# A change to a kernel

A Trainium2 kernel in raw Bass. Each change is traced through the code before it is run; then its result is given, and at the end why.

## The inputs

From the reference program:

~~~python
D_MODEL = 1024
BATCH = 1
SEQ = 1024
DEPTH = 1
SB_HEAD_DIM = 64
SB_WIDTH = D_MODEL // 4
SB_HEADS = SB_WIDTH // SB_HEAD_DIM
SB_BLOCK = 128
DN_HEAD_DIM = 128
DN_WIDTH = D_MODEL // 2
DN_HEADS = DN_WIDTH // DN_HEAD_DIM
DN_CONV = 4
DN_CHUNK = 64
HG_VAL_DIM = 64
HG_KEY_DIM = 64
HG_WIDTH = D_MODEL // 4
HG_HEADS = HG_WIDTH // HG_VAL_DIM
HG_KEY_WIDTH = HG_HEADS * HG_KEY_DIM
HG_CHUNK = 16
D_MIX = SB_WIDTH + DN_WIDTH + HG_WIDTH
SPLIT_SIZES = (SB_WIDTH, SB_WIDTH, SB_WIDTH,
               3 * DN_WIDTH, DN_WIDTH, DN_HEADS, DN_HEADS,
               HG_KEY_WIDTH, HG_KEY_WIDTH, HG_WIDTH, HG_WIDTH)
D_IN_PROJ = sum(SPLIT_SIZES)
D_FF = -(-8 * D_MODEL // (3 * 256)) * 256
EPS = 1e-6
kernel_name = "hybrid_sb_gdn_hgrn2_trunk"
_drawn_inputs = setup_inputs
def setup_inputs(seed: int = 0) -> dict:
    key = jax.random.key(seed)
    ks = jax.random.split(key, 20)
    f32 = jnp.float32
    def gain(k, shape):
        return 1.0 + 0.02 * jax.random.normal(k, shape, f32)
    dt = jnp.exp(jax.random.uniform(ks[6], (DEPTH, DN_HEADS), f32, math.log(1e-3), math.log(1e-1)))
    return {
        "x": jax.random.normal(ks[0], (BATCH, SEQ, D_MODEL), f32),
        "norm1": gain(ks[1], (DEPTH, D_MODEL)),
        "w_in": jax.random.normal(ks[2], (DEPTH, D_MODEL, D_IN_PROJ), f32) * D_MODEL ** -0.5,
        "sb_gain": gain(ks[3], (DEPTH, SB_HEAD_DIM)),
        "dn_conv": jax.random.normal(ks[4], (DEPTH, DN_CONV, 3 * DN_WIDTH), f32) * DN_CONV ** -0.5,
        "dn_a_log": jnp.log(jax.random.uniform(ks[5], (DEPTH, DN_HEADS), f32, 1.0, 16.0)),
        "dn_dt_bias": dt + jnp.log(-jnp.expm1(-dt)),
        "dn_gain": gain(ks[7], (DEPTH, DN_HEAD_DIM)),
        "hg_lb_logits": 0.1 * jax.random.normal(ks[8], (DEPTH, HG_KEY_WIDTH), f32),
        "hg_gain": gain(ks[9], (DEPTH, HG_VAL_DIM)),
        "w_out": jax.random.normal(ks[10], (DEPTH, D_MIX, D_MODEL), f32) * D_MIX ** -0.5,
        "norm2": gain(ks[11], (DEPTH, D_MODEL)),
        "w_gate": jax.random.normal(ks[12], (DEPTH, D_MODEL, D_FF), f32) * D_MODEL ** -0.5,
        "w_up": jax.random.normal(ks[13], (DEPTH, D_MODEL, D_FF), f32) * D_MODEL ** -0.5,
        "w_down": jax.random.normal(ks[14], (DEPTH, D_FF, D_MODEL), f32) * D_FF ** -0.5,
        "final_norm": gain(ks[15], (D_MODEL,)),
    }
def setup_inputs(seed=0):
    import zlib
    import numpy as np
    out = dict(_drawn_inputs(seed))
    spreads = {}
    factors = {'norm1': 3.024,
     'sb_gain': 5.097,
     'dn_gain': 7.365,
     'hg_gain': 8.0,
     'norm2': 4.456,
     'final_norm': 2.861}
    for name, (base, spread) in spreads.items():
        noise = np.random.default_rng([zlib.crc32(name.encode()), seed]).standard_normal(out[name].shape)
        drawn = base * np.exp(spread * noise) if base else spread * noise
        out[name] = __import__('jax').numpy.asarray(drawn.astype(out[name].dtype))
    for name, factor in factors.items():
        out[name] = (out[name] * factor).astype(out[name].dtype)
    return out
~~~

## The kernel

This version passes the check below. Parts that the changes do not touch are left out, as marked.

~~~python
import concourse.bass as bass
from concourse import mybir
from contextlib import ExitStack
F32 = mybir.dt.float32
F32R = mybir.dt.float32r
BF16 = mybir.dt.bfloat16
I32 = mybir.dt.int32
ALU = mybir.AluOpType
ACT = mybir.ActivationFunctionType
AX = mybir.AxisListType
ds = bass.ds
P = 128
HALF = 512
EPS = 1e-6
LEVELS = 7
def trunk_program(nc, a, out):
    T, D = a["x"].shape[1:]
    F = a["w_gate"].shape[2]
    NT, KT, NF = T // P, D // P, F // P
    SBH = 4
    SBD = a["sb_gain"].shape[1]
# ... lines 22 to 36 left out
    SLOTS = [dn[0], zz[0], dn[1], tile_of("plain", 0, C_HI, 1, I_AT), dn[2], tile_of("swish_chan", 0, C_HQ, 1, HQ_AT),
             dn[3], tile_of("chan", 0, C_HF, 1, HF_AT), dn[4], tile_of("gate", 0, C_HG, 1, G_AT), dn[5], zz[1]]
# ... lines 39 to 45 stand in the diff
    UNITS = []
    for hp in range(2):
        for q in range(NT):
            for at in range(0, (q + 1) * P, HALF):
                for hh in range(2):
                    UNITS.append((hp, q, hh, at, min((q + 1) * P - at, HALF)))
# ... lines 52 to 71 left out
    w_out = a["w_out"][0].rearrange("(k p) n -> p k n", p=P)
    w_gate = a["w_gate"][0].rearrange("(k p) n -> p k n", p=P)
# ... lines 74 to 77 left out
    with ExitStack() as ctx:
        sems = {}
# ... lines 80 to 83 left out
        act_h = sb("act_h", [P, KT, T], F32R)
        act_l = sb("act_l", [P, KT, T], F32R)
        w_h = sb("w_h", [P, 2, KT, P], F32R)
        w_l = sb("w_l", [P, 2, KT, P], F32R)
        with nc.sbuf_tensor("ff_wide", [P, 4, T], F32) as ff_wide:
            pass
        ff_h = sb("ff_h", [P, 2, T], F32R)
        ff_l = sb("ff_l", [P, 2, T], F32R)
        w_raw = sb("w_raw", [P, 2, KT, P])
        ident = sb("ident", [P, P])
# ... lines 94 to 108 left out
        g_all, beta, gc, rest, whole, eg, rk, d_all, vbs, neg_d, eps_q, r_sb = small.values()
# ... lines 110 to 117 left out
        with nc.sbuf_tensor("below", [P, 10 * D], F32), nc.sbuf_tensor("turns", [P, 3, 2, 4, HALF], F32R) as turns:
            pass
        area = sb("area", [P, AREA])
        def carver():
            at = [0]
            def used():
                return at[0]
            def carve(*shape):
                n = 1
                for s in shape:
                    n *= s
                v = area[:, at[0]:at[0] + n]
                at[0] += n
                assert at[0] <= AREA, (at[0] / 256)
                if len(shape) == 2:
                    v = v.rearrange("p (a b) -> p a b", b=shape[1])
                if len(shape) == 3:
                    v = v.rearrange("p (a b c) -> p a b c", b=shape[1], c=shape[2])
                return v
# ... lines 137 to 143 stand in the diff
        carve(NT, D)
        gs = carve(4, HALF)
        def high_low(n):
            v = carve(2 * 4, HALF).rearrange("p (z k) c -> p z k c", z=2)
            return turns[:, n, 0], turns[:, n, 1], v[:, 1], v
        T2, T3, T4 = (high_low(n) for n in range(3))
        w_diff = carve(4, P)
        raw_2 = carve(2 * KT, P).rearrange("p (f k) c -> p f k c", f=2)
        tmp_2 = carve(HALF)
        tmp_0, tmp_1 = gain_row[:, 0:HALF], gain_row[:, HALF:]
        xn_2 = ff_wide[:, 0:2, :]
# ... lines 155 to 160 stand in the diff
        final_row = gs[:, 0:2, :].rearrange("p a b -> p (a b)")
        last_junk = raw_2[:, 0, 0:4, :].rearrange("p k c -> p (k c)")
        carve, used = carver()
# ... lines 164 to 166 left out
        keep, take, att, wt = (carve(2, HALF) for _ in range(4))
# ... lines 168 to 177 left out
        carve, used = carver()
# ... lines 179 to 182 left out
        at = carve(2 * DNH, P).rearrange("p (z h) c -> p z h c", z=2)
# ... lines 184 to 201 left out
        banks = [ctx.enter_context(nc.psum_tensor(f"banks{i}", [P, 2, HALF], F32)) for i in range(4)]
        def bank(n):
            return banks[n // 2][:, n % 2, :]
        for name in ("consts", "gain_loaded", "small_loaded", "norm_ssq", "norm_ln", "norm_rstd", "norm_xn",
                     "norm_turned", "norm_h", "norm_l", "w_loaded0", "w_loaded1", "wh_ready", "wl_ready", "dense_done", "dense_evac",
                     "small_turned", "small_ready", "ab_low"):
            sem(name)
# ... lines 209 to 215 stand in the diff
        for name in """rows_loaded gains_loaded o_stored0 o_stored1 gr_loaded pa_loaded pb_loaded kt_loaded0 kt_loaded1 qt_loaded hin_loaded0 hin_loaded1
                gc_stored zeroed decay_dve decay_act decay_sums pre_act pre_dve
                x_done t_turned t_whole d_done ks_done qs_done h_p vn_done mt_done o_done su_done kdt_done hs_done kk_done kq_done ho_done m_turned
# ... lines 219 to 225 stand in the diff
        def absolute_value(e, dst, src):
            return e.tensor_scalar(dst.bitcast(I32), src.bitcast(I32), 0x7fffffff, None, ALU.bitwise_and)
        block = ctx.enter_context(nc.Block())
        def reach(e, name, count):
            if not isinstance(count, int) or count > 0:
                e.wait_ge(sems[name], count)
        def load_tile(e, w, b, src):
            reach(e, "wl_ready", w - 1)
            e.dma_start(w_raw[:, b, :, 0:NAB] if w == W_AB else w_raw[:, b], src).then_inc(sems[f"w_loaded{b}"], 16)
        def split_high(e, w, b, used=True):
            e.wait_ge(sems[f"w_loaded{b}"], 8 * (w - b) + 16)
            if used:
                reach(e, "dense_done", 2 * (w - 1) + (1 if w == 2 else 0))
            cols = slice(0, NAB if w == W_AB else P)
            e.activation(w_h[:, b, :, cols], w_raw[:, b, :, cols], ACT.Copy).then_inc(sems["wh_ready"], 1)
        def split_low(e, w, b):
            e.wait_ge(sems["wh_ready"], w + 1)
            if w == W_AB:
                e.tensor_tensor(w_h[:, b, :, NAB:2 * NAB], w_raw[:, b, :, 0:NAB], w_h[:, b, :, 0:NAB].bitcast(F32), ALU.subtract).then_inc(sems["wl_ready"], 1)
                return
            e.tensor_tensor(w_l[:, b], w_raw[:, b], w_h[:, b].bitcast(F32), ALU.subtract).then_inc(sems["wl_ready"], 1)
        def dense_part(e, w, b, th, dst, first, last):
            if first == 0:
                e.wait_ge(sems["wl_ready"], w + 1)
            cols = slice(th * HALF, (th + 1) * HALF)
            for k in range(first, last):
# ... lines 252 to 255 left out
                e.matmul(dst, w_h[:, b, k], act_h[:, k, cols], start=(k == 0), stop=False)
                e.matmul(dst, w_h[:, b, k], act_l[:, k, cols], start=False, stop=False)
                mm = e.matmul(dst, w_l[:, b, k], act_h[:, k, cols], start=False, stop=(k == KT - 1))
            if last == KT:
                mm.then_inc(sems["dense_done"], 1)
        def dense_half(e, w, b, th, dst):
            dense_part(e, w, b, th, dst, 0, KT)
        def norm_stats(e, which, n):
# ... lines 264 to 270 stand in the diff
        def norm_length(e, which, n):
            e.wait_ge(sems["norm_ssq"], which * NT + n + 1)
            e.activation(lnv[:, n:n + 1], ssq[:, n:n + 1], ACT.Ln, scale=1.0 / D, bias=eps_col[:, 0:1]).then_inc(sems["norm_ln"], 1)
            e.wait_ge(sems["norm_ln"], which * NT + n + 1)
            e.activation(rstd[:, n:n + 1], lnv[:, n:n + 1], ACT.Exp, scale=-0.5).then_inc(sems["norm_rstd"], 1)
        def norm_high(e, which, n):
            e.wait_ge(sems["norm_turned"], which * NT + n + 1)
            e.activation(act_h[:, :, n * P:(n + 1) * P], banks[n % 2][:, :, :].rearrange("p a (k c) -> p (a k) c", c=P),
                         ACT.Copy).then_inc(sems["norm_h"], 1)
# ... lines 280 to 291 left out
        def norm_scaled(e, which, n):
            e.wait_ge(sems["gain_loaded"], 16 * (which + 1))
            e.wait_ge(sems["norm_rstd"], which * NT + n + 1)
            reach(e, "norm_turned", which * NT + n - 1)
            e.scalar_tensor_tensor(out=(xn_2 if which else xn)[:, n % 2], in0=x_sb[:, n, :], scalar=rstd[:, n:n + 1], in1=gain_row[:, :],
                                   op0=ALU.mult, op1=ALU.mult).then_inc(sems["norm_xn"], 1)
        def norm_low(e, which, n):
            e.wait_ge(sems["norm_h"], which * NT + n + 1)
            e.tensor_tensor(act_l[:, :, n * P:(n + 1) * P], banks[n % 2][:, :, :].rearrange("p a (k c) -> p (a k) c", c=P),
                            act_h[:, :, n * P:(n + 1) * P].bitcast(F32), ALU.subtract).then_inc(sems["norm_l"], 1)
# ... lines 302 to 308 left out
        def norm_turn(e, which, n):
            b = n % 2
            e.wait_ge(sems["norm_xn"], which * NT + n + 1)
            reach(e, "norm_l", which * NT + n - 1)
            for k in range(KT):
                mm = e.transpose(banks[b][:, k // 4, (k % 4) * P:(k % 4 + 1) * P], (xn_2 if which else xn)[:, b, k * P:(k + 1) * P], ident[:, :])
            mm.then_inc(sems["norm_turned"], 1)
# ... lines 316 to 355 left out
        FIRST_ORDER = [(0, 0), (1, 0), (0, 1), (1, 1)] + [(w, th) for w in range(2, 7) for th in range(2)]
# ... lines 357 to 359 left out
        def first_pe(e):
# ... lines 361 to 371 left out
            for m in range(2, len(FIRST_ORDER)):
                w, th = FIRST_ORDER[m]
# ... lines 374 to 401 left out
                e.wait_ge(sems["dense_done"], m + 1)
# ... lines 403 to 418 left out
            e.memset(rem[:, :, 0:1], 1.0).then_inc(sems["k_zero"], 1)
            e.memset(raw[:, :, 0:3], 0.0).then_inc(sems["k_zero"], 1)
# ... lines 421 to 459 left out
        def decay_act(e, part):
# ... lines 461 to 471 left out
            e.activation(whole[:, :, :], rest[:, :, :], ACT.Exp).then_inc(sems["decay_act"], 1)
# ... lines 473 to 480 left out
        def before_mixer_act(e):
            e.wait_ge(sems["q_sq"], before(IS_Q, NH))
            e.wait_ge(sems["k_sq"], before(IS_K, NH))
            e.wait_ge(sems["o_sq"], nend)
# ... lines 485 to 490 left out
        def before_mixer_dve(e):
            e.wait_ge(sems["q_sq"], before(IS_Q, NH))
            e.wait_ge(sems["decay_act"], 7)
            e.wait_ge(sems["pre_act"], 5)
            e.tensor_scalar(eps_q[:, :, :], ssq_qk[:, 0], EPS, P * EPS, ALU.add, ALU.mult).then_inc(sems["pre_dve"], 1)
# ... lines 496 to 499 left out
                                   op0=ALU.mult, op1=ALU.mult).then_inc(sems["pre_dve"], 1)
# ... lines 501 to 514 stand in the diff
                e.wait_ge(sems["dense_evac"], 2 * W_P1 - 1 + th)
            elif BY_DVE[last]:
# ... lines 517 to 532 left out
        def lead_sync(e):
            def store_act(k):
                at = (Q_AT if IS_Q[k] else K_AT - DNH) + CHANNEL[k]
                reach(e, "act_ready", before(GATED, k + 1))
                e.dma_start(cm_dram[at, :, (k % 2) * HALF:(k % 2 + 1) * HALF], cact[:, k % 2, :]).then_inc(sems[f"act_stored{k % 2}"], 16)
            def store_forget(k):
                mix_taken(e, k)
                e.dma_start(cm_dram[HK_AT + k // 2 // NS, :, (k % 2) * HALF:(k % 2 + 1) * HALF], cs[:, k % 2, :]).then_inc(sems[f"hk_stored{k % 2}"], 16)
# ... lines 541 to 550 left out
            def store_tok(k):
# ... lines 552 to 554 left out
                e.dma_start(tm_dram[(k % 2) * HALF:(k % 2 + 1) * HALF, at:at + P]
                            .rearrange("(j p) c -> p j c", p=P), tm_stage[:, k % 2]).then_inc(sems[f"tm_stored{k % 2}"], 16)
            def store_out(k):
# ... lines 558 to 560 left out
                e.dma_start(tm_dram[q * P:(q + 1) * P, SB_AT + hp * P:SB_AT + (hp + 1) * P],
# ... lines 562 to 570 stand in the diff
                    store_forget(k - 2)
# ... lines 572 to 579 left out
        def mix_pe(e):
            e.wait_ge(sems["small_ready"], 6)
            e.wait_ge(sems["decay_dve"], 8)
            def scores(k):
                reach(e, "take_ready", k)
                for j in range(2):
                    hp, q, hh, at, n = UNITS[k + j]
                    rows = slice(hh * SBD, (hh + 1) * SBD)
# ... lines 588 to 613 left out
            def turn(k):
                reach(e, "tm_ready", before(TOKM, k))
                reach(e, "q_sq", before(IS_Q, k))
                if GATED[k]:
                    reach(e, "act_ready", before(GATED, k + 1))
                    src = cact[:, k % 2, :]
                else:
                    mix_taken(e, k)
                    src = raw[:, k // 2 % 2, 3 + (k % 2) * HALF:3 + (k % 2 + 1) * HALF]
                for j in range(4):
                    mm = e.transpose(TURN[:, j * P:(j + 1) * P], src[:, j * P:(j + 1) * P], ident[:, :])
                mm.then_inc(sems["tm_turned"], 1)
# ... lines 626 to 637 left out
        def mix_act(e):
            e.wait_ge(sems["k_zero"], 2)
# ... lines 640 to 643 left out
                e.wait_ge(sems["dense_done"], 2 * W_P1 + k + 1)
# ... lines 645 to 666 left out
            def weights(k):
# ... lines 668 to 670 left out
                e.activation(wt[:, k % 2, 0:n], AT[k % 2][:, 0:n], ACT.Copy).then_inc(sems["wt_ready"], 1)
# ... lines 672 to 676 left out
            def query_squares(k):
# ... lines 678 to 682 left out
                ins.then_inc(sems["q_sq"], 1)
            def key_squares(k):
# ... lines 685 to 690 left out
                ins.then_inc(sems["k_sq"], 1)
            def out_squares(k):
# ... lines 693 to 699 left out
                ins.then_inc(sems["o_sq"], 1)
            for k in range(NH + 5):
                if 1 <= k <= NH:
                    take_dense(k - 1)
                if 2 <= k < NH + 2:
# ... lines 705 to 711 stand in the diff
                if 3 <= k < NH + 3 and IS_Q[k - 3]:
# ... lines 713 to 717 left out
        def mostly_mixed(e):
            e.wait_ge(sems["cm_stored"], 16 * 4)
            for half in range(2):
                e.wait_ge(sems[f"tm_stored{half}"], 16 * (before(TOKM, NH - 2) // 2))
                e.wait_ge(sems[f"act_stored{half}"], 16 * ((before(IS_Q, NH) + before(IS_K, NH)) // 2))
                e.wait_ge(sems[f"hk_stored{half}"], 16 * (before(IS_F, NH) // 2))
# ... lines 724 to 728 left out
        def mixed_to_dram(e):
            e.wait_ge(sems["cm_stored"], 16 * 4)
            for half in range(2):
                e.wait_ge(sems[f"tm_stored{half}"], 16 * (ntok // 2))
                e.wait_ge(sems[f"o_stored{half}"], 16 * (nend // 2))
                e.wait_ge(sems[f"act_stored{half}"], 16 * ((before(IS_Q, NH) + before(IS_K, NH)) // 2))
                e.wait_ge(sems[f"hk_stored{half}"], 16 * (before(IS_F, NH) // 2))
            e.wait_ge(sems["gc_stored"], 16)
            e.wait_ge(sems["q_sq"], before(IS_Q, NH))
            e.wait_ge(sems["k_sq"], before(IS_K, NH))
            e.wait_ge(sems["o_sq"], nend)
            e.wait_ge(sems["av_done"], NH)
        def mix_pool(e):
            def left_after(k):
                hp, q, hh, at, n = UNITS[k]
                reach(e, "left_ready", k + 1)
                reach(e, "take_ready", k + 1)
# ... lines 746 to 752 stand in the diff
            e.wait_ge(sems["k_zero"], 2)
            def stick_left(k):
# ... lines 755 to 759 left out
                e.tensor_tensor_scan(rem[:, hh, at + 1:at + 1 + n], keep[:, k % 2, 0:n], zeros[:, 0:1].to_broadcast([P, n]),
                                     rem[:, hh, at:at + 1] if at else 1.0, ALU.mult, ALU.add).then_inc(sems["left_ready"], 1)
            def convolve(k):
# ... lines 763 to 769 left out
                e.tensor_scalar(cv[:, k % 2], raw[:, s % 2, at + 3:at + 3 + HALF], cw[:, 3, ch:ch + 1], None, ALU.mult).then_inc(sems["conv_step"], 1)
# ... lines 771 to 775 left out
            def gated(k):
# ... lines 777 to 810 left out
        def heads(v):
            return v.rearrange("p (h c) -> p h c", c=P)
# ... lines 813 to 831 left out
        def mixer_sync(e):
# ... lines 833 to 863 left out
            for t in TIMES:
# ... lines 865 to 869 left out
                if t == 0:
# ... lines 871 to 876 stand in the diff
                if live(v) and v > 0:
                    load_channels(v)
        def mixer_pe(e):
            LOW, HIGH = slice(0, 64), slice(64, P)
# ... lines 881 to 890 left out
            def turn(c, lv):
                e.wait_ge(sems["tt"], NX * c + lv + 1)
                reach(e, "t_copied", NU * c + lv)
                for h in range(DNH):
                    for rows in (LOW, HIGH):
                        mm = e.matmul(bank(1)[rows, h * 64:(h + 1) * 64], tb1[rows, c % 2, h, :], ident[rows, rows], start=True, stop=True)
                mm.then_inc(sems["t_turned"], 1)
# ... lines 898 to 921 left out
            def scores(c, q):
# ... lines 923 to 927 left out
                for n in range(2):
# ... lines 929 to 933 left out
                    for g in range(2):
                        for hh in range(2):
                            rows = slice(hh * 64, hh * 64 + 64)
# ... lines 937 to 952 left out
                    e.wait_ge(sems["fin_sb"], c + 1)
# ... lines 954 to 964 left out
                e.wait_ge(sems["at"], c + 1)
# ... lines 966 to 1008 left out
                    e.wait_ge(sems["act_low"], 2 * c)
# ... lines 1010 to 1015 left out
                mm.then_inc(sems["ho_done"], 1)
# ... lines 1017 to 1023 left out
            def step(t):
# ... lines 1025 to 1051 left out
                if live(u):
                    turn(u, 2)
# ... lines 1054 to 1056 left out
                    update(u, 3)
                if live(t):
# ... lines 1059 to 1070 stand in the diff
                    scores(t, 2)
                if live(u):
                    turn(u, 4)
# ... lines 1074 to 1108 left out
        def mixer_act(e):
# ... lines 1110 to 1120 left out
                e.wait_ge(sems["ho_done"], c + 1)
# ... lines 1122 to 1183 left out
            def step(t):
# ... lines 1185 to 1196 left out
                    inverse(u, 1)
                if live(s):
# ... lines 1199 to 1208 stand in the diff
                if live(u, NT - 1):
# ... lines 1210 to 1217 stand in the diff
                    spans(u, 3, 4)
                    inverse(u, 4)
# ... lines 1220 to 1224 left out
                if live(v):
                    decays(v)
# ... lines 1227 to 1232 stand in the diff
                if t == 0:
                    e.wait_ge(sems["zeroed"], 4)
                step(t)
        def mixer_dve(e):
# ... lines 1237 to 1277 left out
            def gated_state(c):
                e.wait_ge(sems["hs_done"], c + 1)
                e.wait_ge(sems["ho_done"], c + 1)
                for g in range(2):
                    for hh in range(2):
                        rows = slice(hh * 64, hh * 64 + 64)
# ... lines 1284 to 1348 left out
            def lengths(c):
                e.wait_ge(sems["dn_sq"], c + 1)
                reach(e, "fin_dn", c)
                e.scalar_tensor_tensor(out=r_dn[:, :], in0=ssq_dn[:, :], scalar=1.0 / P, in1=eps_q[:, c, :], op0=ALU.mult, op1=ALU.add).then_inc(sems["dn_t"], 1)
# ... lines 1353 to 1358 left out
            def final_dn(c):
                e.wait_ge(sems["dn_r"], 2 * c + 2)
                e.wait_ge(sems["gated"], c + 1)
                reach(e, "mt_done", 2 * c)
                final(c, DNH, bank(5), r_dn, P, SBW, gate[:, 0:DNW], "fin_dn")
            def final_hg(c):
                e.wait_ge(sems["hg_r"], 2 * c + 2)
                e.wait_ge(sems["gated"], c + 1)
                reach(e, "mt_done", 2 * c)
                final(c, 4, bank(7), r_hg, HGD, SBW + DNW, gate[:, DNW:], "fin_hg")
            def final_sb(c):
                e.wait_ge(sems["pb_loaded"], 16 * (c + 1))
                reach(e, "mt_done", 2 * c - 1)
                final(c, SBH, pb[:, SB_AT - 2 * DNW:], r_sb[:, c, :], SBD, 0, gain_row[:, 0:SBW], "fin_sb")
            def step(t):
# ... lines 1374 to 1377 left out
                    residual(t)
# ... lines 1379 to 1384 stand in the diff
                    update(u, 1)
# ... lines 1386 to 1431 left out
                if live(u):
                    pack(u, 6)
# ... lines 1434 to 1439 stand in the diff
                    queries(u, 6)
# ... lines 1441 to 1455 left out
        def mixer_pool(e):
# ... lines 1457 to 1472 left out
            def gates(c):
# ... lines 1474 to 1479 left out
                ins.then_inc(sems["gated"], 1)
# ... lines 1481 to 1509 left out
            def step(t):
# ... lines 1511 to 1533 left out
                if live(u):
                    from_start(u)
# ... lines 1536 to 1546 stand in the diff
                if t == -1:
# ... lines 1548 to 1550 left out
                if t == 0:
                    mixed_to_dram(e)
# ... lines 1553 to 1641 stand in the diff
        for p in range(1, PAIRS):
# ... lines 1643 to 1684 left out
        def slot_free(e, u):
            s, i = USE[u]
            kind, p = SEGMENTS[s]
            if kind == "down":
                e.wait_ge(sems["down_done"], 16 * p + 8 * (i // 2 + 1))
            elif FOURS[s]:
                e.wait_ge(sems["use_done"], len(ORDER) * WINDEX[s] + i + 1)
            else:
                e.wait_ge(sems["gu_done"], (3, 4, 7, 8)[2 * s + i // 2])
# ... lines 1694 to 1700 stand in the diff
                kind, p = SEGMENTS[s]
                e.wait_ge(sems["fl"], max(FIRST_USE[s - 1] - 4, 0))
                if s == 2:
                    e.wait_ge(sems["wl_ready"], W_FF + 2)
                for f in range(2):
                    if kind == "down":
                        rows = w_down[:, 2 * p + f, :].rearrange("p (k c) -> p k c", c=P)
                    else:
                        rows = src[kind][:, :, ds((2 * p + f) * P, P)]
                    e.dma_start(raw_of(s)[:, f], rows).then_inc(sems[f"raw_loaded{s % 2}"], 16)
            e.wait_ge(sems["ff_low"], 4 * PAIRS)
            e.dma_start(final_row, a["final_norm"].partition_broadcast(P)).then_inc(sems["gain_loaded"], 16)
        def ff_pe(e):
            def whole(m, u, th, dst, first=0, last=KT):
                cols = slice(th * HALF, (th + 1) * HALF)
                for k in range(first, last):
                    e.matmul(dst, slot(w_h, u + k // 4)[:, k % 4], act_h[:, k, cols], start=(k == 0), stop=False)
                    e.matmul(dst, slot(w_h, u + k // 4)[:, k % 4], act_l[:, k, cols], start=False, stop=False)
                    mm = e.matmul(dst, slot(w_l, u + k // 4)[:, k % 4], act_h[:, k, cols], start=False, stop=(k == KT - 1))
                if last == KT:
# ... lines 1721 to 1737 stand in the diff
                    whole(n, 2 * f, th, bank(4 + n))
                for n, (f, th) in enumerate(C1_ORDER):
                    e.wait_ge(sems["fl"], 2 * f + 2)
                    whole(4 + n, 4 + 2 * f, th, bank(n))
# ... lines 1742 to 1776 left out
            def down(s):
                p = SEGMENTS[s][1]
                e.wait_ge(sems["ff_low"], 4 * p + 4)
                e.wait_ge(sems["silu"], 4)
                for c, (t, n) in enumerate(down_order(p)):
# ... lines 1782 to 1784 left out
                    rows = slice(t * P, (t + 1) * P)
# ... lines 1786 to 1791 left out
                    mm.then_inc(sems["down_done"], 1)
# ... lines 1793 to 1799 left out
        def ff_act(e):
# ... lines 1801 to 1809 left out
            def ff_high(p, q):
                f, th = q // 2, q % 2
# ... lines 1812 to 1816 left out
                e.activation(ff_part(ff_h, last_h, p, f, slice(th * HALF, (th + 1) * HALF)), gs_at(q), ACT.Copy).then_inc(sems["ff_high"], 1)
# ... lines 1818 to 1820 left out
            def first_pair():
                for n in range(4):
                    f, th = C0_ORDER[n]
                    e.wait_ge(sems["gu_done"], n + 1)
# ... lines 1825 to 1830 left out
                e.wait_ge(sems["gu_done"], 6)
# ... lines 1832 to 1842 left out
                    e.wait_ge(sems["ff_low"], ff_split(p - 1, q))
# ... lines 1844 to 1859 left out
                        e.wait_ge(sems["ff_low"], ff_split(p - 1, 1))
# ... lines 1861 to 1882 left out
        def ff_pool(e):
# ... lines 1884 to 1886 left out
            def ff_low(p, q):
                f, th = q // 2, q % 2
                cols = slice(th * HALF, (th + 1) * HALF)
                e.wait_ge(sems["ff_high"], ff_split(p, q))
# ... lines 1891 to 1893 left out
                                ALU.subtract).then_inc(sems["ff_low"], 1)
# ... lines 1895 to 1924 left out
        def ff_dve(e):
# ... lines 1926 to 1954 left out
            def first_pair():
# ... lines 1956 to 1971 left out
                for n in range(2):
                    f, th = C1_ORDER[n]
                    e.wait_ge(sems["gu_done"], 5 + n)
# ... lines 1975 to 1977 left out
                for n in range(2, 4):
                    f, th = C1_ORDER[n]
                    e.wait_ge(sems["gu_done"], 5 + n)
# ... lines 1981 to 2014 left out
            def add(p, c):
                t, n = down_order(p)[c]
                e.wait_ge(sems["down_done"], 16 * p + c + 1)
                dst = x_sb[:, t, n * HALF:(n + 1) * HALF]
                e.tensor_tensor(dst, dst, bank(4 + (16 * p + c) % 4), ALU.add).then_inc(sems["x_added"], 1)
# ... lines 2020 to 2025 left out
                                           op0=ALU.mult, op1=ALU.mult).then_inc(sems["out_ready"], 1)
# ... lines 2027 to 2048 left out
        def last_act(e):
            first = 16 * (PAIRS - 1)
            for c, (t, n) in enumerate(LAST_ORDER):
                e.wait_ge(sems["x_added"], first + c + 1)
                e.wait_ge(sems["norm_ssq"], 2 * NT + c)
                dst = ssq_last if n else ssq
                e.activation(last_junk, x_sb[:, t, n * HALF:(n + 1) * HALF], ACT.Square, accum_out=dst[:, t:t + 1]).then_inc(sems["norm_ssq"], 1)
                e.wait_ge(sems["norm_ssq"], 2 * NT + c + 1)
                if n == 0:
                    e.activation(lnv[:, t:t + 1], ssq[:, t:t + 1], ACT.Copy, scale=1.0 / D, bias=EPS).then_inc(sems["half_sum"], 1)
# ... lines 2059 to 2063 left out
        def last_sync(e):
            for t in range(NT):
                for n in range(2) if t == NT - 1 else (1,):
                    cols = slice(n * HALF, (n + 1) * HALF) if t == NT - 1 else slice(0, D)
                    e.wait_ge(sems["out_ready"], 2 * t + n + 1)
                    e.dma_start(out_rows[:, t, cols], x_sb[:, t, cols]).then_inc(sems["out_stored"], 16)
            e.wait_ge(sems["out_stored"], 16 * (NT + 1))
# ... lines 2071 to 2073 left out
        def _(e):
            for n in range(NT // 2):
                e.dma_start(x_sb[:, 2 * n:2 * n + 2, :], x_rows[:, 2 * n:2 * n + 2, :]).then_inc(sems[f"x_loaded{n}"], 16)
# ... lines 2077 to 2088 left out
                    e.dma_start(gain_row[:, at:at + width], a[name][0].partition_broadcast(P)).then_inc(sems["gains_loaded"], 16)
# ... lines 2090 to 2096 stand in the diff
            e.wait_ge(sems["h_qe"], NX * NT)
            e.wait_ge(sems["h_ke"], NX * NT)
            for n in range(NT // 2):
                if n == 2:
# ... lines 2101 to 2115 stand in the diff
        def _(e):
            assert masks(e) == CONSTS
# ... lines 2118 to 2171 left out
~~~

## The check

Each version is built for the chip and then run in the instruction-level simulator with its race detector on. The run must end, and the outputs must be finite and agree with the reference within bounds. A version can fail by a data race, a semaphore race, a deadlock, NaN or inf, wrong values, a read of memory that it has not written, or a refusal by the build. The simulator fills memory that was never written with NaN and refuses most reads of bytes that still belong to an earlier tile.

## Change 1, to the kernel above

~~~diff
--- before.py
+++ after.py
@@ -39,7 +39,7 @@
     NS = len(SLOTS)
     NH = 4 * NS
     W_AB, W_P1, W_OUT = 0, 7, 7 + 2 * NS
-    W_FF = W_OUT + 2 * KT
+    W_FF = W_OUT + 8
     NAB = 2 * DNH
     SB_AT = 3 * DNW + 2 * HGW
     TM = SB_AT + SBW
@@ -137,7 +137,7 @@
             return carve, used
         carve, used = carver()
         x_sb = carve(NT, D)
-        x_t = carve(4, HALF)
+        carve(4, HALF)
         xn = carve(2, D)
         junk = carve(D)
         carve, used = carver()
@@ -155,6 +155,13 @@
         junk_2 = T4[3][:, :, :, T - P - HALF:].rearrange("p z k c -> p (z k) c")
         T1 = (act_h[:, 0:4, HALF:], act_l[:, 0:4, HALF:], ff_wide[:, 2:4, :].rearrange("p f (k c) -> p (f k) c", c=HALF))
         lo_cols, hi_cols = slice(0, HALF), slice(HALF, T)
+        def quarters(v):
+            return v.rearrange("p a k c -> p (a k c)").rearrange("p (q c) -> p q c", c=HALF)
+        def rows_of(v):
+            return v.rearrange("p a c -> p (a c)").rearrange("p (q c) -> p q c", c=HALF)
+        OUT_H = ((quarters(w_h[:, :, :, :]), rows_of(ff_h[:, :, :])), (turns[:, 0, 0], turns[:, 0, 1]))
+        OUT_L = ((quarters(w_l[:, :, :, :]), rows_of(ff_l[:, :, :])), (turns[:, 1, 0], turns[:, 1, 1]))
+        OUT_RAW = (quarters(w_raw[:, :, :, :]), quarters(raw_2[:, :, :, :]))
         MOVING = {"p1": (act_h[:, 0:4, lo_cols], act_l[:, 0:4, lo_cols]), "p2": (act_h[:, 4:8, lo_cols], act_l[:, 4:8, lo_cols]),
                   "p3": (act_h[:, 4:8, hi_cols], act_l[:, 4:8, hi_cols]), "p4": T4[0:2], "p5": T1[0:2], "p6": T2[0:2], "p7": T3[0:2]}
         last_h, last_l = (v.rearrange("p k c -> p (k c)").rearrange("p (f c) -> p f c", c=T) for v in T2[0:2])
@@ -209,7 +216,7 @@
         for name in ("z_done", "keep_ready", "take_ready", "left_ready", "a_ready", "a_turned", "wt_ready", "av_done", "o_evac",
                      "mix_evac0", "mix_evac1", "conv_step", "conv_done", "sg_ready", "act_ready",
                      "tm_turned", "tm_ready", "tm_stored0", "tm_stored1", "cm_stored", "act_stored0", "act_stored1", "hk_stored0", "hk_stored1",
-                     "q_sq", "k_sq", "o_sq", "out_evac", "k_zero"):
+                     "q_sq", "k_sq", "o_sq", "k_zero"):
             sem(name)
         for n in range(NT // 2):
             sem(f"x_loaded{n}")
@@ -219,7 +226,7 @@
                 f_ln hg_sq hg_r t_copied kdt vn act_high eb kde h_el dn_sq dn_r egr span
                 r xy tt hs_new f_log h_b h_sc e_sub e_cut act_low s_new h_qe m at0 dn_t fin_dn fin_hg fin_sb
                 qd at vb gated h_dl t_init qb kdc h_ke kd
-                x_turned x1_ready gu_done ff_high ff_low down_done x_added out_ready out_stored
+                x1_ready gu_done ff_high ff_low down_done x_added out_ready out_stored
                 raw_loaded0 raw_loaded1 use_done fh fl s_made silu ffv copied c11 c22 c21 t_raw t_high t_low_pool
                 half_sum""".split():
             sem(name)
@@ -264,7 +271,7 @@
             if which == 0:
                 e.wait_ge(sems[f"x_loaded{n // 2}"], 16)
             else:
-                e.wait_ge(sems["x1_ready"], KT if n < NT // 2 else 2 * KT)
+                e.wait_ge(sems["x1_ready"], NT + n + 1)
             reach(e, "norm_ssq", which * NT + n)
             dst, src = (junk_2, x_sb[:, n, :].rearrange("p (k c) -> p k c", c=P)) if which else (junk, x_sb[:, n, :])
             e.activation(dst, src, ACT.Square, accum_out=ssq[:, n:n + 1]).then_inc(sems["norm_ssq"], 1)
@@ -501,14 +508,26 @@
             e.wait_ge(sems["pre_dve"], 4)
         Z, AT, O, TURN = [bank(2), bank(3)], [bank(4), bank(5)], bank(6), bank(7)
         Ov = O[:, 0:2 * P].rearrange("p (u h d) -> p u h d", u=2, h=2)
+        def load_out(e, n, half):
+            if n == 1 or half == 0:
+                e.wait_ge(sems["wl_ready"], W_OUT + n * (2 * half + 2))
+            rows = w_out[:, 4 * half:4 * half + 4, n * HALF:(n + 1) * HALF]
+            e.dma_start(OUT_RAW[half], rows).then_inc(sems["raw_loaded1" if half else "w_loaded0"], 16)
+        def out_high(e, n, j):
+            half, at = j // 2, 2 * (j % 2)
+            e.wait_ge(sems["raw_loaded1" if half else "w_loaded0"], 16 * (n + 1 if half else (W_OUT + 1) // 2 + n + 1))
+            e.activation(OUT_H[n][half][:, at:at + 2, :], OUT_RAW[half][:, at:at + 2, :], ACT.Copy).then_inc(sems["wh_ready"], 1)
+        def out_low(e, n, j):
+            half, at = j // 2, 2 * (j % 2)
+            e.wait_ge(sems["wh_ready"], W_OUT + 4 * n + j + 1)
+            e.tensor_tensor(OUT_L[n][half][:, at:at + 2, :], OUT_RAW[half][:, at:at + 2, :],
+                            OUT_H[n][half][:, at:at + 2, :].bitcast(F32), ALU.subtract).then_inc(sems["wl_ready"], 1)
         def mix_tile(w):
             i, (kind, col, per, at) = (w - W_P1) // NS, SLOTS[(w - W_P1) % NS]
             return w_in[:, :, ds(per * i + col, P)]
         def lead_tile(e, w):
             if w < W_OUT:
                 load_tile(e, w, w % 2, mix_tile(w))
-            elif w < W_OUT + 2:
-                load_tile(e, w, w % 2, w_out[:, :, ds((w - W_OUT) * P, P)])
         def mix_free(e, k, th):
             last = k - 2 + th if k == NH else k - 2
             if last < 0:
@@ -562,9 +581,11 @@
                             o_stage[:, u % 2]).then_inc(sems[f"o_stored{u % 2}"], 16)
             for w in range(W_P1, W_P1 + 3):
                 lead_tile(e, w)
+            load_out(e, 0, 1)
             for k in range(NH + 5):
                 if k == NH:
                     load_early(e)
+                    load_out(e, 0, 0)
                 if 2 <= k < NH + 2 and (IS_Q[k - 2] or IS_K[k - 2]):
                     store_act(k - 2)
                 if 2 <= k < NH + 2 and IS_F[k - 2]:
@@ -705,7 +726,7 @@
                     weights(k - 2)
                 if k < NH:
                     sticks(k)
-                    if k % 2 == 0:
+                    if k % 2 == 0 and W_P1 + k // 2 + 1 < W_OUT:
                         split_high(e, W_P1 + k // 2 + 1, (W_P1 + k // 2 + 1) % 2)
                 if 1 <= k <= NH and CONV[k - 1]:
                     conv_gate(k - 1)
@@ -746,7 +767,7 @@
                 reach(e, "a_turned", k - 1)
                 e.tensor_tensor(att[:, k % 2, 0:n], take[:, k % 2, 0:n], rem[:, hh, at:at + n], ALU.mult).then_inc(sems["a_ready"], 1)
             for k in range(NH):
-                if k % 2 == 0:
+                if k % 2 == 0 and W_P1 + k // 2 + 1 < W_OUT:
                     split_low(e, W_P1 + k // 2 + 1, (W_P1 + k // 2 + 1) % 2)
                 left_after(k)
         def mix_dve(e):
@@ -871,6 +892,8 @@
                     mixed_to_dram(e)
                 if live(t):
                     load_rest(t)
+                if t in (4, 5):
+                    load_out(e, 1, t - 4)
                 if live(v) and v > 0:
                     load_keys(v)
                     load_queries(v)
@@ -1059,12 +1082,12 @@
                     query_intra(t)
                 if live(u):
                     turn(u, 3)
-                if t == NT:
-                    out_product(e, 3)
                 if live(u):
                     pack(u, 4)
                 if live(s):
                     mix_turn(s, 1)
+                if t == NT:
+                    out_product(e, 3)
                 if live(u):
                     update(u, 4)
                 if live(t):
@@ -1199,10 +1222,6 @@
                     high(s, 0)
                 if live(u):
                     from_start(u)
-                if t == NT - 1:
-                    split_high(e, W_OUT + 1, (W_OUT + 1) % 2)
-                if t == NT:
-                    out_taken(e, 1)
                 if live(u):
                     inverse(u, 2)
                     spans(u, 0, 3)
@@ -1210,8 +1229,6 @@
                     to_end(u)
                 if live(u):
                     inverse(u, 3)
-                if t == NT - 1:
-                    out_taken(e, 0)
                 if live(s):
                     high(s, 1)
                 if live(u):
@@ -1227,6 +1244,8 @@
                 if live(u):
                     inverse(u, 5)
                     whole_inverse(u)
+                if 0 <= t < 4:
+                    out_high(e, 0, t)
             for t in TIMES:
                 if t == -1:
                     e.wait_ge(sems["zeroed"], 1)
@@ -1379,6 +1398,8 @@
                 if live(u):
                     pack(u, 1)
                     running(u)
+                if t == NT:
+                    out_add(e, 1)
                 if live(s):
                     final_hg(s)
                 if live(u):
@@ -1434,6 +1455,10 @@
                     queries(u, 3)
                 if live(t):
                     final_dn(t)
+                if t == NT - 1:
+                    for n in range(NT // 2):
+                        e.wait_ge(sems[f"x_loaded{n}"], 32)
+                    out_add(e, 0)
                 if live(u):
                     queries(u, 4)
                     queries(u, 5)
@@ -1536,11 +1561,11 @@
                     keys(u, 3)
                     keys(u, 4)
                     keys(u, 5)
-                if t == NT - 1:
-                    split_low(e, W_OUT + 1, (W_OUT + 1) % 2)
                 if live(u):
                     keys(u, 6)
                     values(u)
+                if 0 <= t < 4:
+                    out_low(e, 0, t)
             for t in TIMES:
                 if t == -2:
                     e.wait_ge(sems["z_done"], NH // 2)
@@ -1553,89 +1578,77 @@
                     for v in (sc[:, :, :, :], state[:, :, :], hstate[:, :, :]):
                         e.memset(v, 0.0).then_inc(sems["zeroed"], 1)
                 step(t)
-        NO = 2 * KT
+        NO = 2 * NT
         def out_bank(i):
             return bank(i % 2 if i < 4 else 4 + i % 2)
-        def out_tile(i):
-            return w_out[:, :, i % KT * P:(i % KT + 1) * P]
         def out_product(e, i):
-            w = W_OUT + i
+            n, t = i // NT, i % NT
+            rows = slice(t * P, (t + 1) * P)
+            if n == 0:
+                e.wait_ge(sems["act_low"], 2 * t + 2)
             if i == 0:
-                e.wait_ge(sems["act_low"], NT)
                 e.wait_ge(sems["tt"], NX * NT)
             if i == 1:
                 e.wait_ge(sems["t_copied"], NU * NT)
-            if i == KT:
-                e.wait_ge(sems["act_low"], 2 * NT)
             if i in (2, 3) or i >= 6:
-                e.wait_ge(sems["out_evac"], i - 1)
-            e.wait_ge(sems["wl_ready"], w + 1)
-            dense_half(e, w, w % 2, i // KT, out_bank(i))
-        def out_sync(e):
-            for i in range(4, NO):
-                load_tile(e, W_OUT + i, (W_OUT + i) % 2, out_tile(i))
+                e.wait_ge(sems["x1_ready"], i - 1)
+            for half in range(2):
+                e.wait_ge(sems["wl_ready"], W_OUT + 4 * n + 2 * half + 2)
+                for k in range(4):
+                    h, l = act_h[:, 4 * half + k, rows], act_l[:, 4 * half + k, rows]
+                    e.matmul(out_bank(i), h, OUT_H[n][half][:, k, :], start=(half == 0 and k == 0), stop=False)
+                    e.matmul(out_bank(i), h, OUT_L[n][half][:, k, :], start=False, stop=False)
+                    mm = e.matmul(out_bank(i), l, OUT_H[n][half][:, k, :], start=False, stop=(half == 1 and k == 3))
+            mm.then_inc(sems["dense_done"], 1)
+        def out_add(e, i):
+            n, t = i // NT, i % NT
+            e.wait_ge(sems["dense_done"], 2 * W_OUT + i + 1)
+            dst = x_sb[:, t, n * HALF:(n + 1) * HALF]
+            e.tensor_tensor(dst, dst, out_bank(i), ALU.add).then_inc(sems["x1_ready"], 1)
         def out_pe(e):
-            def turn(i):
-                e.wait_ge(sems["out_evac"], i + 1)
-                e.wait_ge(sems["act_low"], 2 * NT)
-                reach(e, "x1_ready", i - 1)
-                for j in range(4):
-                    mm = e.transpose(bank(6 + i % 2)[:, j * P:(j + 1) * P], x_t[:, i % 4, j * P:(j + 1) * P], ident[:, :])
-                mm.then_inc(sems["x_turned"], 1)
             for i in range(4, NO):
                 out_product(e, i)
-                for turned in ((2 * i - 8, 2 * i - 7) if i < 7 else (i - 1,)):
-                    turn(turned)
-                if 10 <= i < 14:
-                    norm_turn(e, 1, i - 10)
-            turn(NO - 1)
-        def out_taken(e, i):
-            e.wait_ge(sems["dense_done"], 2 * W_OUT + i + 1)
-            reach(e, "x_turned", i - 3)
-            e.activation(x_t[:, i % 4, :], out_bank(i), ACT.Copy).then_inc(sems["out_evac"], 1)
-            split_high(e, W_OUT + i + 2, (W_OUT + i) % 2, used=False)
+                if i >= NT + 2:
+                    norm_turn(e, 1, i - NT - 2)
         def out_act(e):
-            for i in range(2, NO):
-                out_taken(e, i)
-                if i == 9:
-                    for n in range(2):
-                        norm_stats(e, 1, n)
-                        norm_length(e, 1, n)
-                if 10 <= i < 14:
-                    if i < 12:
-                        norm_stats(e, 1, i - 8)
-                        norm_length(e, 1, i - 8)
-                    norm_high(e, 1, i - 10)
-            for n in range(NT // 2, NT):
+            e.wait_ge(sems["ho_done"], NT)
+            for j in range(4):
+                out_high(e, 1, j)
+            for f in range(2):
+                e.wait_ge(sems["dense_done"], 2 * W_OUT + NT)
+                split_gate(e, f)
+            for n in range(NT):
                 norm_stats(e, 1, n)
                 norm_length(e, 1, n)
-                if n > NT // 2:
-                    norm_high(e, 1, n - 1)
-            norm_high(e, 1, NT - 1)
+                if n >= 2:
+                    norm_high(e, 1, n - 2)
+            for n in range(NT - 2, NT):
+                norm_high(e, 1, n)
         def out_pool(e):
-            for i in range(2, NO + 2):
-                split_low(e, W_OUT + i, (W_OUT + i) % 2)
+            e.wait_ge(sems["ho_done"], NT)
+            e.wait_ge(sems["gated"], NT)
+            e.wait_ge(sems["fin_sb"], NT)
+            for j in range(4):
+                out_low(e, 1, j)
+            for f in range(2):
+                split_low(e, W_FF + f, (W_FF + f) % 2)
+        def load_gate(e, f):
+            b = (W_FF + f) % 2
+            e.dma_start(w_raw[:, b], w_gate[:, :, f * P:(f + 1) * P]).then_inc(sems[f"w_loaded{b}"], 16)
+        def split_gate(e, f):
+            b = (W_FF + f) % 2
+            e.wait_ge(sems[f"w_loaded{b}"], 16 * ((W_OUT + 1 - b) // 2 + (1 if b else 3)))
+            e.activation(w_h[:, b], w_raw[:, b], ACT.Copy).then_inc(sems["wh_ready"], 1)
         def out_dve(e):
-            for n in range(NT // 2):
-                e.wait_ge(sems[f"x_loaded{n}"], 32)
-            for i in range(NO):
-                e.wait_ge(sems["x_turned"], i + 1)
-                th, n = i // KT, i % KT
-                dst = x_sb[:, 4 * th:4 * th + 4, n * P:(n + 1) * P]
-                e.tensor_tensor(dst, dst, heads(bank(6 + i % 2)), ALU.add).then_inc(sems["x1_ready"], 1)
-                if i == 8:
-                    norm_scaled(e, 1, 0)
-                    norm_scaled(e, 1, 1)
-                if 9 <= i < 13:
-                    norm_low(e, 1, i - 9)
-                    if i < 11:
-                        norm_scaled(e, 1, i - 7)
-            norm_scaled(e, 1, 4)
-            norm_scaled(e, 1, 5)
-            for n in range(NT // 2, NT):
+            for i in range(2, NO):
+                out_add(e, i)
+                n = i - NT
+                if n >= 0:
+                    norm_scaled(e, 1, n)
+                if n >= 2:
+                    norm_low(e, 1, n - 2)
+            for n in range(NT - 2, NT):
                 norm_low(e, 1, n)
-                if n + 2 < NT:
-                    norm_scaled(e, 1, n + 2)
         PAIRS = NF // 2
         ORDER = ("p1", "p2", "p6", "p7", "p5", "p4", "p3")
         SEGMENTS = [("gate", 0), ("up", 0)]
@@ -1694,7 +1707,7 @@
         def product_done(e, s, i):
             e.wait_ge(sems["use_done"], len(ORDER) * WINDEX[s] + i + 1)
         def raw_loaded(e, s):
-            e.wait_ge(sems[f"raw_loaded{s % 2}"], 32 * (s // 2 + s % 2))
+            e.wait_ge(sems[f"raw_loaded{s % 2}"], 32 * (s // 2 + 2 * (s % 2)))
         def ff_sync(e):
             src = {"gate": w_gate, "up": w_up}
             for s in range(2, len(SEGMENTS)):
@@ -1721,17 +1734,14 @@
                     mm.then_inc(sems["gu_done"], 1)
             def first_pair():
                 e.wait_ge(sems["norm_l"], NT + NT // 2)
-                e.wait_ge(sems["out_evac"], NO)
-                e.wait_ge(sems["x1_ready"], 2 * KT)
+                e.wait_ge(sems["x1_ready"], NO)
                 e.wait_ge(sems["wl_ready"], W_FF + 1)
-                whole(0, 0, 0, bank(4))
-                norm_turn(e, 1, 4)
+                whole(0, 0, 0, bank(4), 0, KT // 2)
+                norm_turn(e, 1, NT - 2)
+                whole(0, 0, 0, bank(4), KT // 2, KT)
+                norm_turn(e, 1, NT - 1)
                 e.wait_ge(sems["wl_ready"], W_FF + 2)
-                whole(1, 2, 0, bank(5), 0, KT // 2)
-                norm_turn(e, 1, 5)
-                whole(1, 2, 0, bank(5), KT // 2, KT)
-                norm_turn(e, 1, 6)
-                norm_turn(e, 1, 7)
+                whole(1, 2, 0, bank(5))
                 e.wait_ge(sems["norm_l"], 2 * NT)
                 for n in range(2, 4):
                     f, th = C0_ORDER[n]
@@ -2090,7 +2100,6 @@
             lead_sync(e)
             mostly_mixed(e)
             mixer_sync(e)
-            load_tile(e, W_OUT + 2, W_OUT % 2, out_tile(2))
             e.wait_ge(sems["vn_done"], NT)
             e.wait_ge(sems["qs_done"], NT)
             e.wait_ge(sems["kd"], NT - 1)
@@ -2101,15 +2110,15 @@
                     e.wait_ge(sems["o_done"], NT)
                     e.wait_ge(sems["h_p"], 4 * NT)
                 e.dma_start(x_sb[:, 2 * n:2 * n + 2, :], x_rows[:, 2 * n:2 * n + 2, :]).then_inc(sems[f"x_loaded{n}"], 16)
-            load_tile(e, W_OUT + 3, (W_OUT + 3) % 2, out_tile(3))
             e.wait_ge(sems["fin_sb"], NT)
             e.wait_ge(sems["gated"], NT)
             e.dma_start(gain_row[:, :], a["norm2"][0].partition_broadcast(P)).then_inc(sems["gain_loaded"], 16)
-            out_sync(e)
+            e.wait_ge(sems["wl_ready"], W_OUT + 6)
+            for f in range(2):
+                load_gate(e, f)
+            e.wait_ge(sems["wl_ready"], W_OUT + 8)
             for f in range(2):
                 e.dma_start(raw_2[:, f], w_up[:, :, f * P:(f + 1) * P]).then_inc(sems["raw_loaded1"], 16)
-            for f in range(2):
-                load_tile(e, W_FF + f, (W_FF + f) % 2, w_gate[:, :, f * P:(f + 1) * P])
             ff_sync(e)
             last_sync(e)
         @block.gpsimd
~~~

### Trace

1. Hunks in order.
- `W_FF`: 47 to 39 (NS=12, W_OUT=31). `x_t` becomes an unnamed carve, so later offsets stay.
- New views: `OUT_H[0]`/`OUT_L[0]` over w_h, ff_h, w_l and ff_l; `OUT_H[1]`/`OUT_L[1]` over turns 0 and 1; `OUT_RAW` over w_raw and raw_2.
- Semaphores `out_evac` and `x_turned` go; `norm_stats` waits x1_ready NT+n+1.
- New `load_out`, `out_high`, `out_low`; `lead_tile` and the mix splits stop at w=30.
- Lead and mixer sync issue four weight loads. PE product 3 moves after `mix_turn(s, 1)`. ACT and Pool split in steps 0..3. DVE adds 0 and 1 in steps 7 and 8.
- `out_product` has tokens stationary and 512 columns moving; banks 0, 1, 4, 5.
- `out_*` rewritten, gate loads and splits new, raw_loaded1 count raised, first pair reordered, sync tail reordered.

2. Shapes. `quarters(w_h)` turns [P,2,8,128] into [P,4,512]; `rows_of(ff_h)` turns [P,2,1024] into [P,4,512]. `w_out[:, 4*half:4*half+4, n*HALF:...]` is [P,4,512]. The matmul takes [128,128] stationary F32R and [128,512] moving F32R and fills one 2 KiB bank, the limit the Trainium skill's PSUM page gives. H and L views are F32R and are written by ACT Copy or subtract. `start` is true only for half 0, k 0, and `stop` only on the 24th matmul. Output rows are tokens, as in `x_sb[:, t, ...]`, so dropping the transposes is sound algebra.

3. w_loaded0. Tiles 0, 2..30 give 16 loads, 256. `load_out(0,0)` makes 272; `out_high(0, 0..1)` waits 16*(16+0+1)=272. `load_out(1,0)` makes 288; the wait is 16*18=288. Gate f=1 has b=40%2=0: 16*(16+3)=304, the nineteenth load. Gate f=0 has b=1: tiles 1..29 are 15 loads, and the wait is 16*(15+1)=256, the sixteenth. All agree.

4. raw_loaded1. The out loads give 16 and 32; the two up loads give 64. `raw_loaded(1)` is 32*(0+2)=64; s=3 is 32*(1+2)=96 after two more loads. Even s uses raw_loaded0 and is unchanged.

5. Can two loads on one semaphore be in flight and fill each other's count? `load_out(1,0)` waits wl_ready 33 and `load_out(1,1)` waits 35; those lows follow highs that waited for the earlier full load. The gate load on w_loaded0 follows wl_ready 37, and up loads follow 39. The two up loads share a semaphore, but the wait is for both. No mixed count remains.

6. wh/wl counts. The last mix split is k=44, w=30; at k=46, 31<31 is false, so wl_ready stands at 31. Lows for n=0 make 35, for n=1 39, gate 41. Product waits are 33, 35 (n=0) and 37, 39 (n=1). `split_low(39)` waits wh_ready 40, given by the first `split_gate`. `W_FF + 2` is 41. Every target is reached exactly.

7. Overwrites of raws. `load_out(0,0)` waits wl_ready 31, so w_raw is read out. `load_out(1,1)` waits 35, when all four lows of n=0 are done. Gate loads wait 37, both lows of half 0 for n=1; up loads wait 39. Each low waited for its high, so both readers are covered.

8. Overwrites of w_h and w_l. `out_high(0,0)` carries no dense_done wait. But ACT already ran `take_dense(47)`, whose wait is 2*W_P1+47+1=62=2*W_OUT, so every mix product is complete. Pool reaches w_l through wh_ready 32. `split_gate` waits `2 * W_OUT + NT`=70, products 0..7, the last readers of the n=0 views; Pool follows by wh_ready. Closed.

9. xn_2 is the same memory as ff_h, half 1 of OUT_H[0]. `norm_scaled(1,0)` comes after `out_add(8)`, which waited dense_done 71, so product 7 no longer reads it.

10. act_h rewritten by `norm_high(1,n)`: its readers for token tile n end with product 8+n. ACT waited x1_ready 8+n+1 in `norm_stats`, and that add waited for product 8+n. `norm_low` on DVE follows its own add. Closed for n=0, 3 and 7 alike.

11. Banks. Products 2 and 3 reuse 0 and 1 after x1_ready 1 and 2. Product 6 waits 5, so add 4 has left bank 4; product 15 waits 14, add 13. `norm_turn(1,0)` writes banks 0, 1 after product 10's wait for 9, covering adds 2 and 3. First pair writes bank 4 after x1_ready 16. Product 5 now waits act_low 12 rather than following a wait for 16. Bank 5's `final_dn` reader should precede the last mix turns, whose inputs it makes; those turn lines are left out.

12. Circular wait in the mixer? PE product 3 needs add 1; DVE issues add 1 in step 8 before `final_hg(7)`; `mix_turn(7,1)` should need that final. With product 3 after the turn and products 1 and 2 ahead of it in queue order, adds 0 and 1 can be met. Product 0 needs act_low 2 and wl_ready 35, from steps 0..3. Add 0 needs x_loaded 32; sync issues those loads before its fin_sb wait, and their named waits are on o_done, h_p, kd and the like. The exact PE positions of products 0..2 are left out.

13. Circular wait in the tail? DVE at n=2: add 10, `norm_scaled(2)` needs norm_turned 9, issued by PE right after product 10; then `norm_low(0)` needs high(0), which ACT issues after stats(2), already fed by add 10. n=7: scaled needs turned 14, turn 5 after product 15; low 5 needs high 5. Then first pair waits norm_l 12 (14 come), runs turns 6 and 7 with norm_l 13 and 14; highs and lows 6, 7 follow. The count of turns is 6+2=8. ACT's gate splits before the norms need only sync's loads, gated by Pool's lows at 37. No cycle.

14. Placement of new live data. `turns` aliases area floats 10240..22528; OUT_H[1] is 10240..14336, OUT_L[1] 14336..18432; junk_2 is in 18432..22528, apart. ACT writes them after its last `high(s, 1)` and ho_done 8; Pool adds gated and fin_sb. raw_2 is floats 23040..25088, filled from the lead phase on, and ff_h/ff_l from steps 2..3. Whether the mix or mixer carves reach raw_2's range stands in lines left out. The printed first carve ends at 13312, and nothing printed puts a mixer buffer in ff_wide.

15. Weighing: counts, reuse and order close everywhere the printed lines allow. The riskiest new access is the early raw_2 load, whose neighbours are unseen; next is the DVE add 0 inside step 7, closed by `x_loaded` 32 and dense_done 63. The act overwrite is closed by `e.wait_ge(sems["x1_ready"], NT + n + 1)`. No fault is shown, so the forecast is a pass, with the residue on hidden carves.

Verdict before the run: it passes the check (chance of passing: 73 in 100).

### Result

The version passed the check. It also gave the right result on a Trainium2 chip.

## Why change 1 passed

A near version failed with a semaphore race:

~~~text
SemaphoreRace: Activation (I-2234) waits for semaphore $111 w_loaded1 >= 80, which can be met by SP (I-91) (incremented it to 80) and also by SP (I-92) (incremented it to 96): on hardware the wait may pass after either.
~~~

From that version to this one:

~~~diff
--- before.py
+++ after.py
@@ -513,8 +513,8 @@
                 e.wait_ge(sems["wl_ready"], W_OUT + n * (2 * half + 2))
             rows = w_out[:, 4 * half:4 * half + 4, n * HALF:(n + 1) * HALF]
-            e.dma_start(OUT_RAW[half], rows).then_inc(sems[f"w_loaded{half}"], 16)
+            e.dma_start(OUT_RAW[half], rows).then_inc(sems["raw_loaded1" if half else "w_loaded0"], 16)
         def out_high(e, n, j):
             half, at = j // 2, 2 * (j % 2)
-            e.wait_ge(sems[f"w_loaded{half}"], 16 * ((W_OUT + 1 - half) // 2 + n + 1))
+            e.wait_ge(sems["raw_loaded1" if half else "w_loaded0"], 16 * (n + 1 if half else (W_OUT + 1) // 2 + n + 1))
             e.activation(OUT_H[n][half][:, at:at + 2, :], OUT_RAW[half][:, at:at + 2, :], ACT.Copy).then_inc(sems["wh_ready"], 1)
         def out_low(e, n, j):
@@ -1638,5 +1638,5 @@
         def split_gate(e, f):
             b = (W_FF + f) % 2
-            e.wait_ge(sems[f"w_loaded{b}"], 16 * ((W_OUT + 1 - b) // 2 + 3))
+            e.wait_ge(sems[f"w_loaded{b}"], 16 * ((W_OUT + 1 - b) // 2 + (1 if b else 3)))
             e.activation(w_h[:, b], w_raw[:, b], ACT.Copy).then_inc(sems["wh_ready"], 1)
         def out_dve(e):
@@ -1708,5 +1708,5 @@
             e.wait_ge(sems["use_done"], len(ORDER) * WINDEX[s] + i + 1)
         def raw_loaded(e, s):
-            e.wait_ge(sems[f"raw_loaded{s % 2}"], 32 * (s // 2 + s % 2))
+            e.wait_ge(sems[f"raw_loaded{s % 2}"], 32 * (s // 2 + 2 * (s % 2)))
         def ff_sync(e):
             src = {"gate": w_gate, "up": w_up}
~~~

The fragile spot is the early load. `lead_sync` issues tiles 7, 8 and 9, then `load_out(e, 0, 1)`, which meets no wait because `if n == 1 or half == 0:` is false. The near version counted it on `w_loaded1`. Odd tiles 1, 3, 5, 7 and 9 bring that semaphore to 80, exactly what `split_high` for tile 9 awaits: 8*(9-1)+16. The weight load behind it brings 96. The message names SP I-91 (80) and I-92 (96); that these are tile 9 and `load_out(e, 0, 1)` is likely, by value and adjacency. Every later odd tile's wait would also stand 16 too low: tile 11 waits for 96.

Here `"raw_loaded1" if half else "w_loaded0"` gives the early load its own count. The constants follow: `out_high` waits 16 and 32 for half 1, the gate waits 256 on `w_loaded1`, and `raw_loaded(1)` waits 64. `load_out(e, 0, 0)` may stay on `w_loaded0`, since it waits `wl_ready` 31, after every mix tile has been consumed.

The deciding rule comes from the message and from the Trainium skill's DMA page: two DMAs in flight on one semaphore can fill each other's count. The kernel before the change had no such unguarded load among the tile loads.

The trace in hindsight. The forecast was right. Steps 3 to 5 carry it: the counts 272, 288, 304, 256, 64 and 96 recount correctly. Step 5 asked the right question but never named `load_out(e, 0, 1)`, the one load issued without a wait beside tiles 7 to 9; step 4 only counts it on its own semaphore. Step 13 is false in "need only sync's loads": `split_gate` in `out_act` also follows a wait for dense_done 70, as step 8 says; no cycle results. Steps 11, 12 and 14 rested on left-out lines: bank 5's reader, the positions of products 0 to 2, and the carves near `raw_2`. The passing run found no conflict or deadlock there, and the separate chip run gave the right result.

To carry over. When a change issues a DMA earlier, beside loads still in flight, check that its completion semaphore is not one on which those loads' waits count without including it, and if it is moved, recount every later wait on both semaphores.
